# A change to a kernel

A Trainium2 kernel in raw Bass for eight cores. Each change is traced through the code before it is run; then its result is given, and at the end why.

## The inputs

From the reference program:

~~~python
D_MODEL = 1024
BATCH = 1
SEQ = 2048
DEPTH = 1
CHUNK = 64
Q_BLOCK = 128
EPS = 1e-6
FOX_HEADS = 8
FOX_HD = 64
FOX_W = FOX_HEADS * FOX_HD
MLA_HEADS = 8
MLA_NOPE = 64
MLA_ROPE = 32
MLA_V = 64
Q_LORA = 256
KV_LORA = 128
ROPE_THETA = 10000.0
MLA_W = MLA_HEADS * MLA_V
MIX_W = FOX_W + MLA_W
IN_SIZES = (FOX_W, FOX_W, FOX_W, FOX_HEADS, Q_LORA, KV_LORA, MLA_ROPE)
IN_COLS = int(sum(IN_SIZES))
IN_SPLITS = [int(s) for s in np.cumsum(IN_SIZES)[:-1]]
D_FF = 4 * D_MODEL
kernel_name = "hymba_fox_mla_sqrelu_block"
_drawn_inputs = setup_inputs
def setup_inputs(seed: int = 0) -> dict:
    key = jax.random.key(seed)
    ks = jax.random.split(key, 16)
    L = DEPTH
    def w(k, shape, fan_in):
        return jax.random.normal(k, shape, jnp.float32) * fan_in ** -0.5
    def gain(k, shape):
        return 1.0 + 0.05 * jax.random.normal(k, shape, jnp.float32)
    return {
        "x": jax.random.normal(ks[0], (BATCH, SEQ, D_MODEL), jnp.float32),
        "g_mix": gain(ks[1], (L, D_MODEL)),
        "w_in": w(ks[2], (L, D_MODEL, IN_COLS), D_MODEL),
        "b_f": 3.0 + 0.5 * jax.random.normal(ks[3], (L, FOX_HEADS), jnp.float32),
        "g_q": gain(ks[4], (L, Q_LORA)),
        "w_q_up": w(ks[5], (L, Q_LORA, MLA_HEADS * (MLA_NOPE + MLA_ROPE)), Q_LORA),
        "g_kv": gain(ks[6], (L, KV_LORA)),
        "w_kv_up": w(ks[7], (L, KV_LORA, MLA_HEADS * (MLA_NOPE + MLA_V)), KV_LORA),
        "w_o": w(ks[8], (L, MIX_W, D_MODEL), MIX_W),
        "g_mlp": gain(ks[9], (L, D_MODEL)),
        "w_ff1": w(ks[10], (L, D_MODEL, D_FF), D_MODEL),
        "w_ff2": w(ks[11], (L, D_FF, D_MODEL), D_FF),
        "g_final": gain(ks[12], (D_MODEL,)),
    }
def setup_inputs(seed=0):
    import zlib
    import numpy as np
    out = dict(_drawn_inputs(seed))
    spreads = {}
    factors = {'g_mix': 2.825, 'g_q': 8.0, 'g_kv': 8.0, 'g_mlp': 4.827}
    for name, (base, spread) in spreads.items():
        noise = np.random.default_rng([zlib.crc32(name.encode()), seed]).standard_normal(out[name].shape)
        drawn = base * np.exp(spread * noise) if base else spread * noise
        out[name] = __import__('jax').numpy.asarray(drawn.astype(out[name].dtype))
    for name, factor in factors.items():
        out[name] = (out[name] * factor).astype(out[name].dtype)
    return out
~~~

## The kernel

This version passes the check below. Parts that the changes do not touch are left out, as marked.

~~~python
from contextlib import ExitStack
import numpy as np
import concourse.bass as bass
from concourse import mybir
F32 = mybir.dt.float32
F32R = mybir.dt.float32r
BF16 = mybir.dt.bfloat16
ALU = mybir.AluOpType
ACT = mybir.ActivationFunctionType
AX_X = mybir.AxisListType.X
CORES = 8
P = 128
SEQ, D_MODEL, D_FF = 2048, 1024, 4096
HEADS, HD = 8, 64
ROPE = 32
MLA_K = HD + ROPE
CHUNK = 64
EPS = 1e-6
ROPE_THETA = 10000.0
Q_LORA, KV_LORA = 256, 128
KC = D_MODEL // P
OWN = SEQ // CORES
BT = 256
BLOCKS = 1 + SEQ // BT
# ... lines 25 to 32 left out
W_K, W_V = W_HEADS + KV_LORA, W_HEADS + MISC
# ... lines 34 to 57 left out
def project(nc, io, keep, feat, v_dram, aug, fixed):
    with ExitStack() as ctx:
# ... lines 60 to 62 left out
        XC = KC // QTR
# ... lines 64 to 75 left out
        Q_SLOTS, Q_RAW = 3, 2
# ... lines 77 to 80 left out
        square, lanes = sb("square", [P, 2, XC, BT]), sb("lanes", [P, 2, XC, BT])
        rstd, rstd_t = sb("rstd", [P, 2, BT]), sb("rstd_t", [P, BLOCKS, 2])
        var, dev = sb("var", [P, 2, BT]), sb("dev", [P, 2, BT])
        root, rough = sb("root", [P, BT]), sb("rough", [P, BT])
        lat_raw, lat_sq = sb("lat_raw", [P, 2, BT]), sb("lat_sq", [P, 2, BT])
        lat_n = sb("lat_n", [P, BT])
        ql_raw = keep["absorb_raw"][:, :, :].rearrange("p a b -> p (a b)").rearrange("p (i c) -> p i c", i=2)
        ql_sq = sb("ql_sq", [P, 2, BT])
        pack = sb("pack", [P, 2, PACK])
        kr_a, kr_b = sb("kr_a", [P, 2, ROPE]), sb("kr_b", [P, 2, ROPE])
        trig = sb("trig", [P, 2, 2, 2 * ROPE])
# ... lines 92 to 97 left out
        ident, trig_q = keep["ident"], keep["trig_q"]
        banks = [keep["psum"][:, i, :].rearrange("p (a c) -> p a c", a=2) for i in range(8)]
        lat_ps, sum_ps = banks[2], banks[7]
# ... lines 101 to 107 stand in the diff
        x_landed = [sem(f"x_landed{i}") for i in range(QTR)]
        w_landed = [sem(f"w_landed{i}") for i in range(RAW)]
        wq_landed = [sem(f"wq_landed{i}") for i in range(Q_RAW)]
        trig_landed = [sem(f"trig_landed{i}") for i in range(2)]
        x_high, x_ready, squared, summed = sem("x_high"), sem("x_ready"), sem("squared"), sem("summed")
        w_high, w_ready = sem("w_high"), sem("w_ready")
        wq_high, wq_ready = sem("wq_high"), sem("wq_ready")
        plain_done, plain_high = sem("plain_done"), sem("plain_high")
        absorb_high, absorb_split = sem("absorb_high"), sem("absorb_split")
        nq, absorb = absorb_places(keep)
        q_chunk_done, k_done, lat_done, v_done = sem("q_chunk_done"), sem("k_done"), sem("lat_done"), sem("v_done")
        sums_done, var_done, dev_done = sem("sums_done"), sem("var_done"), sem("dev_done")
        rstd_t_done, lat_in, k_read, v_read, q_read = (sem("rstd_t_done"), sem("lat_in"), sem("k_read"),
                                                       sem("v_read"), sem("q_read"))
        lat_squared, q_lat_squared = sem("lat_squared"), sem("q_lat_squared")
# ... lines 123 to 125 left out
        q_split, absorb_landed = sem("q_split"), sem("absorb_landed")
        up_landed, up_high, up_ready = sem("up_landed"), sem("up_high"), sem("up_ready")
        rope_done, rope_in, rope_added = sem("rope_done"), sem("rope_in"), sem("rope_added")
        k_high, k_low = sem("k_high"), sem("k_low")
# ... lines 130 to 132 left out
        PLACE = {n: i for i, n in enumerate([1, 2, 0, *range(3, BLOCKS)])}
        QUARTERS = [(n, q) for q in range(QTR) for n in (1, 2)] + [(n, q) for n in (0, *range(3, BLOCKS)) for q in range(QTR)]
        XI = {x: i for i, x in enumerate(QUARTERS)}
        RINGED = [x for x in QUARTERS if x[1] > 0]
# ... lines 137 to 146 stand in the diff
            return (wk_hi, wk_lo, i, W_K) if i < KC else (wv_hi, wv_lo, i - KC, W_V)
        def rope_raw(r):
            first = 4 * (r // 2) + r % 2
            return keep["q_raw"][2 * ROPE:3 * ROPE, first:first + 3:2, :]
        with nc.Block() as block:
            @block.sync
            def _(sp):
# ... lines 154 to 161 left out
                def load_w(i):
                    if i >= RAW:
                        sp.wait_ge(w_ready, i - RAW + 1)
                    src, width = (io["w_k"][i], W_K) if i < KC else (io["w_v"][i - KC], W_V)
                    sp.dma_start(w_raw[:, i % RAW, 0:width], src).then_inc(w_landed[i % RAW], 16)
                def load_wq(i):
                    if i >= Q_RAW:
                        sp.wait_ge(wq_ready, i - Q_RAW + 1)
                    sp.dma_start(wq_raw[:, i % Q_RAW, :], io["w_q"][i]).then_inc(wq_landed[i % Q_RAW], 16)
# ... lines 171 to 180 left out
                def store_keys(n, b):
                    sp.wait_ge(k_low, 2 * (n - 1) + b + 1)
# ... lines 183 to 185 left out
                def store_values(n, t):
                    sp.wait_ge(v_read, 2 * (n - 1) + t + 1)
                    sp.dma_start(v_dram[:, :, 2 * (n - 1) + t, :].rearrange("h p d -> p h d"),
                                 v_stage[t].rearrange("p g c -> p (g c)").rearrange("p (h d) -> p h d", h=HEADS)
                                 ).then_inc(v_stored[t], 16)
# ... lines 191 to 203 left out
                for q in range(QTR):
                    load_x(0, q)
                load_wq(0)
# ... lines 207 to 225 stand in the diff
                    if n + 1 < BLOCKS:
                        for q in range(QTR):
                            load_x(n + 1, q)
                    else:
# ... lines 230 to 232 left out
                        sp.wait_ge(q_split, 1)
                        sp.dma_start(keep["absorb_raw"][:, :, :], io["w_absorb"]).then_inc(absorb_landed, 16)
# ... lines 235 to 243 left out
                sp.wait_ge(absorb_landed, 16)
                for b in range(2):
                    sp.wait_ge(k_stored[b], 32 * (BLOCKS - 1))
                    sp.wait_ge(v_stored[b], 16 * (BLOCKS - 1))
                    sp.wait_ge(gate_stored[b], 16 * (BLOCKS - 1))
            @block.gpsimd
            def _(pool):
                def add(out, a, b):
                    return nc.gpsimd.tensor_tensor(out, a, b, ALU.add)
                def add_squares(n, q):
# ... lines 254 to 257 left out
                    if q > 1:
                        pool.wait_ge(summed, ADDED[n, q - 1])
                    add(lane, lane, square[:, RING[n, q] % 2]).then_inc(summed, 1)
                    if q == QTR - 1:
                        pool.wait_ge(summed, ADDED[n, q])
                        add(lane[:, 0, :], lane[:, 0, :], lane[:, 1, :]).then_inc(summed, 1)
                def low_keys(n, b):
                    pool.wait_ge(k_high, 2 * (n - 1) + b + 1)
                    nc.gpsimd.tensor_tensor(k_stage[:, b, 1].bitcast(F32R), k_stage[:, b, 1], k_stage[:, b, 0],
                                            ALU.subtract).then_inc(k_low, 1)
# ... lines 268 to 277 left out
                for n in range(3, BLOCKS):
                    if n > 3:
                        low_keys(n - 1, 1)
                    if n + 1 < BLOCKS:
                        for q in range(QTR):
                            add_squares(n + 1, q)
                    else:
                        pool.wait_ge(up_high, 1)
# ... lines 286 to 303 stand in the diff
                    i, place = XI[n, q], PLACE[n]
                    act.wait_ge(x_landed[i % QTR], 16 * (i // QTR + 1))
                    if n in (0, 3):
# ... lines 307 to 311 left out
                    nc.scalar.activation(act_hi[:, place % 2, cols(q, XC), :], x_sb[:, i % QTR, :, :], ACT.Copy
                                         ).then_inc(x_high, 1)
                    if q == 0:
                        if place >= 2:
                            before = ("x", [1, 2, 0, *range(3, BLOCKS)][place - 2])
                            act.wait_ge(sums_done, ORDER[before] + 1)
                        dst = lanes[:, place % 2]
                    else:
                        ring = RING[n, q]
                        if ring >= 2:
                            act.wait_ge(summed, ADDED[RINGED[ring - 2]])
                        dst = square[:, ring % 2]
                    nc.scalar.activation(dst, x_sb[:, i % QTR, :, :], ACT.Square).then_inc(squared, 1)
                def high_weight(i):
# ... lines 326 to 328 left out
                    hi, _, c, width = w_place(i)
                    nc.scalar.activation(hi[:, c, :], w_raw[:, i % RAW, 0:width], ACT.Identity, scale=gains[:, c:c + 1]
                                         ).then_inc(w_high, 1)
                def high_query_weight(c):
                    act.wait_ge(wq_landed[c % Q_RAW], 16 * (c // Q_RAW + 1))
                    if c >= Q_SLOTS:
                        act.wait_ge(q_chunk_done, c - Q_SLOTS + 1)
# ... lines 336 to 344 stand in the diff
                        act.wait_ge(sums_done, ORDER["lat", n - 2] + 1)
                    nc.scalar.activation(lat_sq[:, n % 2, :], lat_raw[:, n % 2, :], ACT.Square).then_inc(lat_squared, 1)
                def values(n, t):
                    act.wait_ge(v_done, 2 * (n - 1) + t + 1)
                    act.wait_ge(rstd_t_done, n)
                    if n > 1:
                        act.wait_ge(v_stored[t], 16 * (n - 1))
                        act.wait_ge(turned, n - 1)
                    else:
                        act.wait_ge(w_ready, 2 * KC)
                    scale = rstd_t[:, n, t:t + 1]
                    nc.scalar.activation(pack[:, t, GATE0:PACK], v_ps[t][:, 0, HALF // 2:HALF // 2 + MISC], ACT.Identity,
                                         scale=scale)
                    nc.scalar.activation(v_stage[t], v_ps[t][:, :, 0:HALF // 2], ACT.Identity, scale=scale).then_inc(v_read, 1)
                def high_keys(n, b):
                    act.wait_ge(k_read, 2 * (n - 1) + b + 1)
                    nc.scalar.activation(k_stage[:, b, 0].bitcast(F32R), k_stage[:, b, 1], ACT.Copy).then_inc(k_high, 1)
                def gates(n):
                    if n == 1:
                        act.wait_ge(const_landed, 16 * 7)
                    act.wait_ge(turned, n)
                    nc.scalar.activation(keep["krs"][0:GATE0, cols(n - 1, BT)], turn_ps[0:GATE0, :], ACT.Copy)
                    if n > 1:
                        act.wait_ge(gate_done, n - 1)
                    steps = ((gate_z, turn_ps[rows, :], ACT.Identity, 1.0, bias[rows, :]),
                             (gate_e, gate_z[rows, :], ACT.Abs, 1.0, 0.0),
                             (gate_e, gate_e[rows, :], ACT.Exp, -1.0, 0.0),
                             (gate_l, gate_e[rows, :], ACT.Ln, 1.0, 1.0))
                    for k, (dst, src, func, scale, add) in enumerate(steps):
                        op = nc.scalar.activation(dst[rows, :], src, func, scale=scale, bias=add)
                        if k == 0:
                            op.then_inc(turn_read, 1)
                            act.wait_ge(turn_read, n)
                        elif k < 3:
                            op.then_inc(gate_step, 1)
                            act.wait_ge(gate_step, 2 * (n - 1) + k)
                        else:
                            op.then_inc(gate_log, 1)
                for kind, *which in FIRST_LOADS:
# ... lines 384 to 423 stand in the diff
                            high(n + 1, q)
                    else:
# ... lines 426 to 448 stand in the diff
                nc.vector.memset(ones[:, :], 1.0)
                nc.vector.memset(carry[:, :], 0.0).then_inc(consts_set, 1)
                def low(n, q):
# ... lines 452 to 454 left out
                    nc.vector.tensor_tensor(act_lo[:, place % 2, cols(q, XC), :], x_sb[:, i % QTR, :, :], hi, ALU.subtract
                                            ).then_inc(x_ready, 1)
                def low_weight(i):
                    dve.wait_ge(w_high, i + 1)
                    hi, lo, c, width = w_place(i)
                    nc.vector.scalar_tensor_tensor(lo[:, c, :], w_raw[:, i % RAW, 0:width], gains[:, c:c + 1],
                                                   hi[:, c, :].bitcast(F32), ALU.mult, ALU.subtract).then_inc(w_ready, 1)
                def low_query_weight(c):
                    dve.wait_ge(wq_high, c + 1)
                    nc.vector.scalar_tensor_tensor(wq[1][c % Q_SLOTS], wq_raw[:, c % Q_RAW, :], gains[:, c:c + 1],
                                                   wq[0][c % Q_SLOTS].bitcast(F32), ALU.mult, ALU.subtract).then_inc(wq_ready, 1)
                def variance(norm):
                    kind, _ = norm
# ... lines 468 to 480 stand in the diff
                    link(nc.vector.tensor_tensor(out, root[:, :], rough[:, :], ALU.mult))
                def norm_tokens(n):
                    inverse(("x", n), rstd[:, PLACE[n] % 2, :])
                def by_token(n):
                    if n == 1:
                        dve.wait_ge(const_landed, 16 * 7)
                    for t in range(2):
                        op = nc.vector.tensor_tensor_reduce(junk[:, :], rstd[:, PLACE[n] % 2, cols(t, P)], ident[:, :], 1.0,
                                                            0.0, ALU.mult, ALU.max, rstd_t[:, n, t:t + 1])
                        if t == 0:
                            link(op)
                        else:
                            op.then_inc(rstd_t_done, 1)
                            dve.wait_ge(rstd_t_done, n)
                def read_latent(n):
                    dve.wait_ge(lat_done, n)
                    if n > 2:
                        dve.wait_ge(lat_squared, n - 2)
                    src = lat_ps[:, int(n == 2), :]
                    nc.vector.tensor_tensor(lat_raw[:, n % 2, :], src, rstd[:, PLACE[n] % 2, :], ALU.mult).then_inc(lat_in, 1)
                def rotary_key(n):
                    dve.wait_ge(v_read, 2 * n)
                    dve.wait_ge(trig_landed[n % 2], 16 * ((n + 1) // 2))
                    raw, angle, half = pack[:, :, TURNED:PACK], trig[:, n % 2, :, :], ROPE // 2
                    hi, lo, again = (pack[:, :, cols(k, ROPE)] for k in range(3))
                    nc.vector.tensor_tensor(kr_a[:, :, :], raw, angle[:, :, 0:ROPE], ALU.mult)
                    nc.vector.tensor_tensor(kr_b[:, :, 0:half], raw[:, :, half:], angle[:, :, ROPE:ROPE + half], ALU.mult)
                    link(nc.vector.tensor_tensor(kr_b[:, :, half:], raw[:, :, 0:half], angle[:, :, ROPE + half:], ALU.mult))
                    link(nc.vector.tensor_tensor(kr_a[:, :, :], kr_a[:, :, :], kr_b[:, :, :], ALU.add))
                    link(nc.vector.tensor_copy(hi.bitcast(F32R), kr_a[:, :, :]))
                    nc.vector.tensor_copy(again, hi)
                    nc.vector.tensor_tensor(lo, kr_a[:, :, :], hi, ALU.subtract).then_inc(roped, 1)
                    dve.wait_ge(roped, n)
                def read_keys(n, b):
# ... lines 515 to 519 left out
                    nc.vector.tensor_tensor(k_stage[:, b, 1], k_ps(n, b)[:, :, :], wide(rstd[:, PLACE[n] % 2, :], 2),
                                            ALU.mult).then_inc(k_read, 1)
                def rotate(r):
                    b, odd = divmod(r, 2)
                    if odd == 0:
                        dve.wait_ge(rope_done, b + 1)
                    if r >= 2:
                        dve.wait_ge(rope_added, r - 1)
                    for k, out in enumerate((rope_raw(r), square[2 * ROPE:3 * ROPE, r % 2])):
                        src = rope_ps[b][odd * 2 * ROPE + k * ROPE:odd * 2 * ROPE + (k + 1) * ROPE, :, :]
                        last = nc.vector.scalar_tensor_tensor(out, src, MLA_K ** -0.5, wide(trig_q[cols(k, ROPE), :], 2),
                                                              ALU.mult, ALU.mult)
                    last.then_inc(rope_in, 1)
                def read_queries():
# ... lines 534 to 536 left out
                    nc.vector.tensor_tensor(ql_raw[:, :, :], q_ps[2][:, :, :], wide(r, 2), ALU.mult).then_inc(q_read, 1)
                    for b in range(2):
                        for odd in range(2):
                            heads = slice(4 * b + odd, 4 * b + odd + 3, 2)
                            nc.vector.scalar_tensor_tensor(q_raw[0:HD, heads, :], q_ps[b][cols(odd, HD), :, :], HD ** -0.5,
                                                           wide(r[0:HD], 2), ALU.mult, ALU.mult).then_inc(q_read, 1)
# ... lines 543 to 548 left out
                def norm_query():
# ... lines 550 to 554 left out
                    nc.vector.tensor_tensor(lo[:, :, :], ql_raw[:, :, :], hi[:, :, :].bitcast(F32), ALU.subtract
                                            ).then_inc(q_split, 1)
                    dve.wait_ge(q_split, 1)
                def gate_sums(n):
                    dve.wait_ge(gate_log, n)
                    if n > 2:
                        dve.wait_ge(gate_stored[n % 2], 32 * ((n - 1) // 2))
                    link(nc.vector.scalar_tensor_tensor(gate_l[rows, :], gate_z[rows, :], 0.0, gate_l[rows, :], ALU.min,
                                                        ALU.subtract))
                    link(nc.vector.tensor_tensor_scan(gate_c[rows, :], gate_l[rows, :], gate_l[rows, :], carry[rows, 0:1],
                                                      ALU.add, ALU.bypass))
                    nc.vector.tensor_copy(carry[rows, :], gate_c[rows, BT - 1:BT])
                    link(nc.vector.tensor_copy(gate_hi[rows, n % 2, :], gate_c[rows, :]))
                    nc.vector.tensor_tensor(gate_lo[rows, n % 2, :], gate_c[rows, :], gate_hi[rows, n % 2, :].bitcast(F32),
# ... lines 569 to 611 stand in the diff
                variance(("x", 3))
                norm_tokens(3)
                by_token(3)
                for n in range(3, BLOCKS):
                    if n > 3:
                        read_keys(n - 1, 1)
                    read_latent(n)
# ... lines 619 to 642 stand in the diff
                                                   nq[0][:, cols(b, 2), :].bitcast(F32), ALU.mult, ALU.subtract)
            @block.tensor
            def _(pe):
# ... lines 646 to 667 left out
                def query_up(out, m):
                    for i in range(2):
                        op = product(out, [w[:, i, cols(m, P)] for w in up],
                                     [q[:, i, :] for q in (keep["ql_hi"], keep["ql_lo"])], i == 0, i == 1)
                    return op
                def sum_over(norm, parts):
                    i = ORDER[norm]
                    if i > 0:
                        pe.wait_ge(var_done, i)
# ... lines 677 to 679 left out
                def sums(n):
                    pe.wait_ge(summed, TOTALED[n])
                    sum_over(("x", n), [lanes[:, PLACE[n] % 2, 0, :]])
                def latent_sums(n):
                    pe.wait_ge(lat_squared, n)
                    sum_over(("lat", n), [lat_sq[:, n % 2, :]])
                def turn(n):
                    pe.wait_ge(roped, n)
                    pe.wait_ge(lat_in, max(n, 2))
                    if n > 1:
                        pe.wait_ge(turn_read, n - 1)
# ... lines 691 to 697 stand in the diff
                        pe.wait_ge(k_read, 2)
                    if n == 3 and t == 0:
                        pe.wait_ge(q_read, 1)
# ... lines 701 to 716 stand in the diff
                            if c == KC - 1 and m % 2 == 1:
                                last.then_inc(k_done, 1)
# ... lines 719 to 737 stand in the diff
                        last = product(q_ps[m // 2][:, m % 2, :], [w[c % Q_SLOTS][:, cols(m, P)] for w in wq], acts(0, c),
                                       c == 0 and m % 2 == 0, c == KC - 1, True)
                    last.then_inc(q_chunk_done, 1)
                sums(3)
                for n in range(3, BLOCKS):
                    pe.wait_ge(x_ready, XI[n, QTR - 1] + 1)
                    pe.wait_ge(lat_in, n - 1)
                    pe.wait_ge(turn_read, n - 1)
                    for c in range(KC):
# ... lines 747 to 757 stand in the diff
                        pe.wait_ge(k_read, 2 * (n - 2) + b + 1)
                        for m in (2 * b, 2 * b + 1):
                            for c in range(KC):
                                last = k_part(n, m, c)
                        last.then_inc(k_done, 1)
                        if b == 0:
# ... lines 764 to 779 stand in the diff
def absorb_places(keep):
    w_nq, w_abs = HEADS // 2 * OWN, HEADS // 2 * P
# ... lines 782 to 784 left out
def fox(nc, io, keep, feat, v_dram, aug, fixed):
    with ExitStack() as ctx:
# ... lines 787 to 799 left out
        sums = q_raw[:, 4:8, :]
# ... lines 801 to 813 left out
        nq, absorb = absorb_places(keep)
# ... lines 815 to 829 left out
        before = [("max", 0, k) for k in range(6)] + [("row", 0, 0)]
# ... lines 831 to 854 left out
        rope_raw = q_raw[2 * ROPE:3 * ROPE, :, :]
# ... lines 856 to 862 left out
        with nc.Block() as block:
# ... lines 864 to 894 left out
            def _(pool):
# ... lines 896 to 902 left out
                nc.gpsimd.tensor_tensor(qb[0:HD, heads, :], q_raw[0:HD, heads, :], qa[0:HD, heads, :].bitcast(F32),
                                        ALU.subtract).then_inc(q_ready, 1)
                pool.wait_ge(q_ready, 2)
                rest = qr[2 * ROPE:3 * ROPE, heads, :]
                nc.gpsimd.tensor_copy(rest, rope_raw[:, heads, :]).then_inc(qr_step, 1)
                pool.wait_ge(qr_step, 2)
                nc.gpsimd.tensor_tensor(rest, rope_raw[:, heads, :], rest.bitcast(F32), ALU.subtract).then_inc(qr_ready, 1)
                pool.wait_ge(qr_ready, 2)
            @block.scalar
            def _(act):
                def repeat_keys(h):
                    act.wait_ge(k_landed[h % 2], 32 * (h // 2 + 1))
                    nc.scalar.activation(kb[0:HD, h % 2, :], ka[0:HD, h % 2, :].bitcast(F32), ACT.Copy).then_inc(kb_ready, 1)
# ... lines 916 to 934 left out
                def turn_queries(half):
                    act.wait_ge(q_high, half + 1)
                    heads = cols(half, GROUP)
                    nc.scalar.activation(qb[HD:P, heads, :], qa[0:HD, heads, :].bitcast(F32), ACT.Copy).then_inc(q_turned, 1)
# ... lines 939 to 945 left out
                nc.scalar.activation(by_parity(qabs_hi, 0), absorbed(0), ACT.Copy).then_inc(abs_high, 1)
# ... lines 947 to 949 left out
                nc.scalar.activation(by_parity(qabs_hi, 1), absorbed(1), ACT.Copy).then_inc(abs_high, 1)
# ... lines 951 to 967 left out
            def _(dve):
                link = Chain(dve, dve_step)
                def low_absorbed(g):
                    dve.wait_ge(abs_high, g + 1)
                    nc.vector.tensor_tensor(by_parity(qabs_lo, g), absorbed(g), by_parity(qabs_hi, g).bitcast(F32),
                                            ALU.subtract).then_inc(abs_ready, 1)
                def rotary_rest(half):
                    heads = cols(half, GROUP)
                    rest = qr[2 * ROPE:3 * ROPE, heads, :]
                    nc.vector.tensor_copy(rest, rope_raw[:, heads, :]).then_inc(qr_step, 1)
                    dve.wait_ge(qr_step, half + 1)
                    nc.vector.tensor_tensor(rest, rope_raw[:, heads, :], rest.bitcast(F32), ALU.subtract).then_inc(qr_ready, 1)
                def split_queries(half):
# ... lines 981 to 983 left out
                    nc.vector.tensor_tensor(qb[0:HD, heads, :], q_raw[0:HD, heads, :], qa[0:HD, heads, :].bitcast(F32),
                                            ALU.subtract).then_inc(q_ready, 1)
                def read(x):
                    kind, h, k = x
# ... lines 988 to 1039 left out
            def _(pe):
# ... lines 1041 to 1044 left out
                def score_chunk(x):
                    kind, h, k = x
# ... lines 1047 to 1152 left out
def latent(nc, io, keep, o_hi, o_lo):
    with ExitStack() as ctx:
# ... lines 1155 to 1179 left out
        cleared, added, summed = sem("cleared"), sem("added"), sem("summed")
# ... lines 1181 to 1189 left out
        with nc.Block() as block:
# ... lines 1191 to 1197 left out
            def _(pool):
# ... lines 1199 to 1202 left out
                nc.gpsimd.tensor_tensor(o_lo[:, 0:4, :], keep["q_raw"][:, 0:4, :], o_hi[:, 0:4, :].bitcast(F32),
                                        ALU.subtract).then_inc(fox_ready, 1)
            @block.scalar
            def _(act):
# ... lines 1207 to 1215 left out
                def copy_output(g, t):
# ... lines 1217 to 1219 left out
                    nc.scalar.activation(o_sb[:, t, :], o_ps[:, t, :], ACT.Copy).then_inc(copied, 1)
# ... lines 1221 to 1223 left out
                nc.scalar.activation(wv[0][:, :, :], wv_raw[:, :, :], ACT.Copy).then_inc(wv_high, 1)
                for i in range(NU):
# ... lines 1226 to 1228 left out
                    if i == FOX_AT - 2:
                        act.wait_ge(fox_normed, 1)
                        nc.scalar.activation(o_hi[:, 0:4, :], keep["q_raw"][:, 0:4, :], ACT.Copy).then_inc(fox_high, 1)
                    if i in SPLIT_AT:
                        k = SPLIT_AT.index(i)
                        act.wait_ge(weights_landed, 16 * W_RAW)
                        nc.scalar.activation(w_hi[:, k // 2, cols(k % 2, HALF)], keep["w_raw"][:, k // 2, cols(k % 2, HALF)],
                                             ACT.Copy).then_inc(w_high, 1)
# ... lines 1237 to 1239 left out
            def _(dve):
                link = Chain(dve, dve_step)
# ... lines 1242 to 1260 left out
                def norm(g, t, k):
# ... lines 1262 to 1336 left out
def finish(nc, io, keep, o_hi, o_lo, out):
    with ExitStack() as ctx:
# ... lines 1339 to 1381 left out
        normed, up_done, up_high, up_ready = sem("normed"), sem("up_done"), sem("up_high"), sem("up_ready")
# ... lines 1383 to 1385 left out
        summed, factor_done, y_done, final_in, dev_in, dev_done = (
            sem("summed"), sem("factor_done"), sem("y_done"), sem("final_in"), sem("dev_in"), sem("dev_done"))
# ... lines 1388 to 1393 left out
        with nc.Block() as block:
# ... lines 1395 to 1485 left out
            def _(dve):
                link = Chain(dve, dve_step)
                def low_weight(i):
                    dve.wait_ge(w_high, i + 1 - W_SPLIT)
                    nc.vector.tensor_tensor(w_lo[i % RING], raw[:, i % RAW, :], w_hi[i % RING].bitcast(F32),
                                            ALU.subtract).then_inc(w_ready, 1)
# ... lines 1492 to 1565 left out
                def last_inverse(t):
                    var, dev, r, a = (small[:, k, t:t + 1] for k in (VAR2, DEV2, ROOT2, ROUGH2))
# ... lines 1568 to 1675 left out
        keep = {"psum": kept.enter_context(nc.psum_tensor("psum", [P, 8, HALF], F32))}
# ... lines 1677 to 1741 left out
def kernel(**inputs):
# ... lines 1743 to 1781 left out
    for core in range(CORES):
# ... lines 1783 to 1785 left out
    io = {k: nc.dram_tensor(k, v.shape, mybir.dt.from_np(v.dtype), kind="ExternalInput").ap() for k, v in maps[0].items()}
# ... lines 1787 to 1790 left out
    for core in range(CORES):
        out[core::CORES] = results[core]["out"]
    return out[None]
~~~

## The check

Each version is built for the chip and then run in the instruction-level simulator with its race detector on. The run must end, and the outputs must be finite and agree with the reference within bounds. A version can fail by a data race, a semaphore race, a deadlock, NaN or inf, wrong values, a read of memory that it has not written, or a refusal by the build. The simulator fills memory that was never written with NaN and refuses most reads of bytes that still belong to an earlier tile. The race detector takes semaphore waits and drains, with what follows from them, as order. Queue order serves between TensorE's matmuls and transposes, except in the row-tile case below; on another engine it does not order a compute instruction's write after an earlier compute instruction's read, whatever the distance. It also counts as data races, when nothing orders them, two engines on one PSUM bank and 32-partition quadrant, reads included; two matmuls from different row tiles of one tiling mode into one bank and quadrant; and two Pool instructions in which different Q7 cores both read or both write the same 16 partitions, the cores being counted from each operand's start partition. A wait on an engine's compute instruction covers its earlier compute instructions. Most reads of SBUF or PSUM bytes last written under another tensor's name are refused, padding included.

## Change 1, to the kernel above

~~~diff
--- before.py
+++ after.py
@@ -101,7 +101,7 @@
         turn_ps = lat_ps[0:TURNED, 1, :]
         v_ps = [keep["psum"][:, 3 + 2 * t:5 + 2 * t, :] for t in range(2)]
         q_ps = [banks[0], banks[1], banks[3]]
-        rope_ps, plain_ps = (banks[3], banks[5]), (banks[4], banks[6])
+        rope_ps, plain_ps = (banks[3], banks[4]), (banks[5], banks[6])
         def k_ps(n, b):
             return banks[5 + b] if n == 1 else banks[b]
         gains_landed, const_landed, consts_set = sem("gains_landed"), sem("const_landed"), sem("consts_set")
@@ -137,10 +137,14 @@
         RING = {x: i for i, x in enumerate(RINGED)}
         ADDED = {x: i + 1 + sum(q == QTR - 1 for _, q in RINGED[:i]) for x, i in RING.items()}
         TOTALED = {n: ADDED[n, QTR - 1] + 1 for n in PLACE}
-        NORMS = [("x", 1), ("x", 2), ("lat", 1), ("lat", 2), ("x", 0), ("x", 3), ("q", 0), ("lat", 3)]
-        for n in range(4, BLOCKS):
-            NORMS += [("x", n), ("lat", n)]
+        QUERY_NORM = 5
+        NORMS = [("x", 1), ("x", 2), ("lat", 1), ("lat", 2), ("x", 0)]
+        for n in range(3, BLOCKS):
+            NORMS += [("x", n)] + [("q", 0)] * (n == QUERY_NORM) + [("lat", n)]
         ORDER = {norm: i for i, norm in enumerate(NORMS)}
+        DEVIATIONS = [("x", 1), ("x", 2), ("lat", 1), ("lat", 2), ("x", 0), ("x", 3)]
+        for n in range(3, BLOCKS):
+            DEVIATIONS += [("q", 0)] * (n == QUERY_NORM) + [("lat", n)] + [("x", n + 1)] * (n + 1 < BLOCKS)
         FIRST_LOADS = [x for c in range(KC) for x in (("x", *QUARTERS[c]), ("w", c))]
         rows = slice(GATE0, GATE0 + HEADS)
         def w_place(i):
@@ -207,19 +211,20 @@
                 load_wq(1)
                 for b in range(2):
                     store_keys(1, b)
+                store_values(1, 0)
                 load_wq(2)
-                store_values(1, 0)
                 load_wq(3)
                 store_values(1, 1)
                 for q in range(QTR):
                     load_x(3, q)
+                load_wq(4)
+                store_values(2, 0)
                 for b in range(2):
                     store_keys(2, b)
-                load_wq(4)
-                for t in range(2):
-                    store_values(2, t)
+                store_values(2, 1)
+                load_wq(5)
                 store_gates(1)
-                for i in range(5, KC):
+                for i in range(6, KC):
                     load_wq(i)
                 for n in range(3, BLOCKS):
                     load_trig(n)
@@ -286,18 +291,20 @@
                         nc.gpsimd.tensor_tensor(up_lo_flat, keep["work_raw"][:, :], up_hi_flat.bitcast(F32), ALU.subtract
                                                 ).then_inc(up_ready, 1)
                     low_keys(n, 0)
+                pool.wait_ge(k_low, 2 * (BLOCKS - 1) - 1)
+                for r in range(4):
+                    pool.wait_ge(rope_in, r + 1)
+                    if r >= 2:
+                        pool.wait_ge(rope_added, r - 1)
+                    out = rope_raw(r)
+                    nc.gpsimd.tensor_tensor(out, out, square[2 * ROPE:3 * ROPE, r % 2], ALU.add).then_inc(rope_added, 1)
+                pool.wait_ge(rope_added, 4)
                 low_keys(BLOCKS - 1, 1)
                 pool.wait_ge(k_low, 2 * (BLOCKS - 1))
-                for r in range(4):
-                    if r == 2:
-                        pool.wait_ge(rope_added, 2)
-                        pool.wait_ge(absorb_high, 1)
-                        nc.gpsimd.tensor_tensor(absorb[1], keep["absorb_raw"][:, :, :], absorb[0].bitcast(F32), ALU.subtract
-                                                ).then_inc(absorb_split, 1)
-                        pool.wait_ge(absorb_split, 1)
-                    pool.wait_ge(rope_in, r + 1)
-                    out = rope_raw(r)
-                    nc.gpsimd.tensor_tensor(out, out, square[2 * ROPE:3 * ROPE, r % 2], ALU.add).then_inc(rope_added, 1)
+                pool.wait_ge(absorb_high, 1)
+                nc.gpsimd.tensor_tensor(absorb[1], keep["absorb_raw"][:, :, :], absorb[0].bitcast(F32), ALU.subtract
+                                        ).then_inc(absorb_split, 1)
+                pool.wait_ge(absorb_split, 1)
             @block.scalar
             def _(act):
                 def high(n, q):
@@ -336,9 +343,9 @@
                     nc.scalar.activation(wq[0][c % Q_SLOTS], wq_raw[:, c % Q_RAW, :], ACT.Identity, scale=gains[:, c:c + 1]
                                          ).then_inc(wq_high, 1)
                 def deviation(norm):
-                    i = ORDER[norm]
-                    act.wait_ge(var_done, i + 1)
-                    nc.scalar.activation(dev[:, i % 2, :], var[:, i % 2, :], ACT.Sqrt).then_inc(dev_done, 1)
+                    act.wait_ge(var_done, ORDER[norm] + 1)
+                    kind = int(norm[0] != "x")
+                    nc.scalar.activation(dev[:, kind, :], var[:, kind, :], ACT.Sqrt).then_inc(dev_done, 1)
                 def latent_square(n):
                     act.wait_ge(lat_in, n)
                     if n > 2:
@@ -384,40 +391,40 @@
                     (high if kind == "x" else high_weight)(*which)
                 for i in range(KC, 2 * KC):
                     high_weight(i)
-                deviation(("x", 1))
+                    if i == KC + 2:
+                        deviation(("x", 1))
                 deviation(("x", 2))
-                for n in (1, 2):
-                    latent_square(n)
                 high_query_weight(0)
                 high_query_weight(1)
                 for b in range(2):
                     high_keys(1, b)
-                high_query_weight(2)
+                for n in (1, 2):
+                    latent_square(n)
                 for t in range(2):
                     values(1, t)
                 for q in range(QTR):
                     high(0, q)
-                deviation(("lat", 1))
+                    if q == 1:
+                        deviation(("lat", 1))
+                high_query_weight(2)
                 for b in range(2):
                     high_keys(2, b)
                 values(2, 0)
                 gates(1)
+                values(2, 1)
                 deviation(("lat", 2))
-                deviation(("x", 0))
-                values(2, 1)
                 for q in range(QTR):
                     high_query_weight(Q_SLOTS + q)
                     high(3, q)
+                    if q == 1:
+                        deviation(("x", 0))
                 for c in range(Q_SLOTS + QTR, KC):
                     high_query_weight(c)
+                gates(2)
+                deviation(("x", 3))
                 for n in range(3, BLOCKS):
                     if n > 3:
                         high_keys(n - 1, 1)
-                    else:
-                        gates(2)
-                        deviation(("x", 3))
-                        act.wait_ge(q_read, 1)
-                        nc.scalar.activation(ql_sq[:, :, :], ql_raw[:, :, :], ACT.Square).then_inc(q_lat_squared, 1)
                     latent_square(n)
                     if n + 1 < BLOCKS:
                         for q in range(QTR):
@@ -426,23 +433,26 @@
                         act.wait_ge(up_landed, 16)
                         act.wait_ge(k_done, 2 * (n - 1))
                         nc.scalar.activation(up_hi_flat, keep["work_raw"][:, :], ACT.Copy).then_inc(up_high, 1)
-                    if n == 3:
+                    if n == QUERY_NORM - 1:
+                        act.wait_ge(q_read, 1)
+                        nc.scalar.activation(ql_sq[:, :, :], ql_raw[:, :, :], ACT.Square).then_inc(q_lat_squared, 1)
+                    values(n, 0)
+                    if n == QUERY_NORM:
                         deviation(("q", 0))
-                    for t in range(2):
-                        values(n, t)
-                    deviation(("lat", n))
+                    values(n, 1)
                     high_keys(n, 0)
                     gates(n)
+                    deviation(("lat", n))
                     if n + 1 < BLOCKS:
                         deviation(("x", n + 1))
                 high_keys(BLOCKS - 1, 1)
                 act.wait_ge(k_done, 2 * (BLOCKS - 1))
-                act.wait_ge(absorb_landed, 16)
-                nc.scalar.activation(absorb[0], keep["absorb_raw"][:, :, :], ACT.Copy).then_inc(absorb_high, 1)
                 for b in range(2):
                     act.wait_ge(plain_done, b + 1)
                     nc.scalar.activation(nq[0][:, cols(b, 2), :], plain_ps[b][:, :, :], ACT.Copy, scale=MLA_K ** -0.5
                                          ).then_inc(plain_high, 1)
+                act.wait_ge(absorb_landed, 16)
+                nc.scalar.activation(absorb[0], keep["absorb_raw"][:, :, :], ACT.Copy).then_inc(absorb_high, 1)
             @block.vector
             def _(dve):
                 link = Chain(dve, dve_step)
@@ -468,13 +478,13 @@
                     i = ORDER[norm]
                     dve.wait_ge(sums_done, i + 1)
                     width = {"x": D_MODEL, "lat": KV_LORA, "q": Q_LORA}[kind]
-                    nc.vector.tensor_scalar(var[:, i % 2, :], sum_ps[:, i % 2, :], 1.0 / width, EPS, ALU.mult, ALU.add
-                                            ).then_inc(var_done, 1)
+                    nc.vector.tensor_scalar(var[:, int(kind != "x"), :], sum_ps[:, i % 2, :], 1.0 / width, EPS, ALU.mult,
+                                            ALU.add).then_inc(var_done, 1)
                 def inverse(norm, out):
-                    i = ORDER[norm]
-                    dve.wait_ge(dev_done, i + 1)
-                    v = var[:, i % 2, :]
-                    link(nc.vector.reciprocal(root[:, :], dev[:, i % 2, :]))
+                    kind = int(norm[0] != "x")
+                    dve.wait_ge(dev_done, DEVIATIONS.index(norm) + 1)
+                    v = var[:, kind, :]
+                    link(nc.vector.reciprocal(root[:, :], dev[:, kind, :]))
                     link(nc.vector.tensor_tensor(rough[:, :], root[:, :], root[:, :], ALU.mult))
                     link(nc.vector.tensor_tensor(rough[:, :], rough[:, :], v, ALU.mult))
                     link(nc.vector.tensor_scalar(rough[:, :], rough[:, :], -0.5, 1.5, ALU.mult, ALU.add))
@@ -569,43 +579,50 @@
                                             ALU.subtract).then_inc(gate_done, 1)
                     dve.wait_ge(gate_done, n)
                 def norm_of_latent(n):
-                    variance(("lat", n))
                     inverse(("lat", n), lat_n[:, :])
                     norm_latent(n)
                 dve.wait_ge(consts_set, 1)
                 dve.wait_ge(gains_landed, 16)
                 for kind, *which in FIRST_LOADS:
                     (low if kind == "x" else low_weight)(*which)
-                for i in range(KC, 2 * KC):
+                for i in range(KC, KC + 3):
                     low_weight(i)
                 variance(("x", 1))
-                variance(("x", 2))
+                for i in range(KC + 3, KC + 5):
+                    low_weight(i)
                 norm_tokens(1)
                 by_token(1)
-                read_latent(1)
+                for i in range(KC + 5, 2 * KC):
+                    low_weight(i)
+                variance(("x", 2))
                 for b in range(2):
                     read_keys(1, b)
                 norm_tokens(2)
                 by_token(2)
-                read_latent(2)
-                for c in range(Q_SLOTS):
+                for n in (1, 2):
+                    read_latent(n)
+                for c in range(2):
                     low_query_weight(c)
                 for b in range(2):
                     read_keys(2, b)
                 for q in range(QTR):
                     low(0, q)
+                    if q == 1:
+                        variance(("lat", 1))
+                low_query_weight(2)
                 rotary_key(1)
                 norm_of_latent(1)
-                norm_of_latent(2)
+                variance(("lat", 2))
                 gate_sums(1)
-                variance(("x", 0))
-                norm_tokens(0)
-                rotary_key(2)
                 for q in range(QTR):
                     low_query_weight(Q_SLOTS + q)
                     low(3, q)
+                    if q == 0:
+                        rotary_key(2)
+                        variance(("x", 0))
                 for c in range(Q_SLOTS + QTR, KC):
                     low_query_weight(c)
+                norm_tokens(0)
                 read_queries()
                 dve.wait_ge(q_chunk_done, KC)
                 nc.vector.memset(keep["krs"][GATE0:P, :].bitcast(F32), 1.0)
@@ -619,24 +636,29 @@
                     if n + 1 < BLOCKS:
                         for q in range(QTR):
                             low(n + 1, q)
-                    gate_sums(n - 1)
-                    if n == 3:
+                    norm_of_latent(n - 1)
+                    if n == QUERY_NORM:
                         variance(("q", 0))
                         inverse(("q", 0), lat_n[:, :])
                         norm_query()
+                    gate_sums(n - 1)
                     rotary_key(n)
-                    norm_of_latent(n)
+                    variance(("lat", n))
+                    if n + 1 == BLOCKS:
+                        dve.wait_ge(summed, TOTALED[n])
+                        for r in range(2):
+                            rotate(r)
                     read_keys(n, 0)
                     if n + 1 < BLOCKS:
                         variance(("x", n + 1))
                         norm_tokens(n + 1)
                         by_token(n + 1)
                 n = BLOCKS - 1
+                for r in range(2, 4):
+                    rotate(r)
+                norm_of_latent(n)
                 gate_sums(n)
                 read_keys(n, 1)
-                dve.wait_ge(summed, TOTALED[n])
-                for r in range(4):
-                    rotate(r)
                 for b in range(2):
                     dve.wait_ge(plain_high, b + 1)
                     nc.vector.scalar_tensor_tensor(nq[1][:, cols(b, 2), :], plain_ps[b][:, :, :], MLA_K ** -0.5,
@@ -691,7 +713,7 @@
                     for t in range(2):
                         op = nc.tensor.transpose(turn_ps[:, cols(t, P)], pack[:, t, 0:TURNED], ident[:, :])
                     op.then_inc(turned, 1)
-                def values(n, t, between=None):
+                def values(n, t):
                     if n > 1:
                         pe.wait_ge(v_read, 2 * (n - 2) + t + 1)
                     if n == 1 and t == 1:
@@ -701,16 +723,27 @@
                     for c in range(KC):
                         if n == 1 and t == 0:
                             pe.wait_ge(w_ready, KC + c + 1)
-                        if c == KC // 2 and between is not None:
-                            sums(between)
                         last = v_part(n, t, c)
                     last.then_inc(v_done, 1)
+                def queries_up():
+                    pe.wait_ge(up_ready, 1)
+                    pe.wait_ge(q_split, 1)
+                    pe.wait_ge(v_read, 2 * (BLOCKS - 1) - 1)
+                    for t in range(2):
+                        for m in (2 * t, 2 * t + 1):
+                            last = query_up(rope_ps[t][:, m % 2, :], 4 + m)
+                        last.then_inc(rope_done, 1)
+                    pe.wait_ge(v_read, 2 * (BLOCKS - 1))
+                    for m in range(4):
+                        last = query_up(plain_ps[m // 2][:, m % 2, :], m)
+                        if m % 2 == 1:
+                            last.then_inc(plain_done, 1)
                 pe.wait_ge(consts_set, 1)
                 for c in range(KC):
                     pe.wait_ge(w_ready, c + 1)
                     pe.wait_ge(x_ready, XI[2, c // XC] + 1)
-                    if c == KC - 1:
-                        sums(1)
+                    if c >= KC - 2:
+                        sums(c - (KC - 3))
                     for n in (1, 2):
                         for m in range(4):
                             last = k_part(n, m, c, True)
@@ -719,19 +752,20 @@
                         last = lat_part(n, c, True)
                         if c == KC - 1:
                             last.then_inc(lat_done, 1)
-                sums(2)
                 values(1, 0)
                 values(1, 1)
                 latent_sums(1)
                 values(2, 0)
                 turn(1)
                 latent_sums(2)
-                values(2, 1, between=0)
+                values(2, 1)
                 pe.wait_ge(k_read, 4)
                 pe.wait_ge(v_read, 3)
                 for c in range(KC):
                     pe.wait_ge(wq_ready, c + 1)
                     pe.wait_ge(x_ready, XI[0, c // XC] + 1)
+                    if c == 2:
+                        sums(0)
                     if c == KC // 2:
                         turn(2)
                     for m in range(W_Q // P):
@@ -747,11 +781,13 @@
                         last = lat_part(n, c)
                     last.then_inc(lat_done, 1)
                     values(n, 0)
-                    if n == 3:
+                    if n == QUERY_NORM:
                         pe.wait_ge(q_lat_squared, 1)
                         sum_over(("q", 0), [ql_sq[:, i, :] for i in range(2)])
                     values(n, 1)
                     latent_sums(n)
+                    if n + 1 == BLOCKS:
+                        queries_up()
                     for b in range(2):
                         if n == 3:
                             pe.wait_ge(q_read, 5)
@@ -764,16 +800,6 @@
                             turn(n)
                             if n + 1 < BLOCKS:
                                 sums(n + 1)
-                pe.wait_ge(up_ready, 1)
-                pe.wait_ge(v_read, 2 * (BLOCKS - 1))
-                for t in range(2):
-                    for m in (2 * t, 2 * t + 1):
-                        last = query_up(rope_ps[t][:, m % 2, :], 4 + m)
-                    last.then_inc(rope_done, 1)
-                for m in range(4):
-                    last = query_up(plain_ps[m // 2][:, m % 2, :], m)
-                    if m % 2 == 1:
-                        last.then_inc(plain_done, 1)
 UNIT = 4
 UNITS = KT // UNIT
 MAX_CHUNKS = [(1, 0, None), (1, 1, None), (1, 2, 0), (1, 3, HALF), (0, 0, 0), (0, 1, HALF)]
~~~

### Trace

1. Hunks, in the diff's order.
- `rope_ps` becomes banks 3 and 4, `plain_ps` banks 5 and 6.
- `NORMS` is reordered, with the query norm at block 5, and `DEVIATIONS` is added.
- SP reorders stores and `load_wq`.
- Pool adds the rotary halves after `low_keys(8, 0)`; the absorb split goes last.
- ACT `deviation` and DVE `variance`/`inverse` index `var` and `dev` by kind instead of `i % 2`.
- ACT prologue and loop are reordered, and absorb follows plain.
- DVE prologue: value weights are interleaved with norms, `read_latent(1)` and `(2)` are paired, and `norm_of_latent(n-1)` is delayed into iteration n. Rotates 0 and 1 move into iteration 8.
- PE: `between` is dropped, `sums(2)` moves into the first chunk loop, `sums(0)` goes to c == 2, and `queries_up` goes into iteration 8.

2. Norm order. `NORMS` is x1, x2, l1, l2, x0, x3, l3, x4, l4, x5, q0, l5, x6 and so on to l8 at index 17. PE issues `sums(c - (KC - 3))`: c=6 gives 1 and c=7 gives 2. Then come l1, l2, x0 and x3, then per block l(n) and x(n+1), with q0 between x5 and l5. DVE `variance` and ACT `deviation` follow the same sequence. `DEVIATIONS` comes out identical. The counts agree.

3. Is `var[:, 0]` overwritten while still needed? `variance(("x", 2))` comes after `norm_tokens(1)`, which waited `dev_done` 1 (the ACT read) and linked its own reads. x0 follows `norm_tokens(2)`, and x3 follows `norm_tokens(0)`. For kind 1, l2 follows `norm_of_latent(1)`, l3 follows `norm_of_latent(2)`, and q0 in block 5 follows `norm_of_latent(4)` and is inverted before `variance(("lat", 5))`. `dev` is safe because each sqrt waits on the newer `var_done`. This closes.

4. Delayed latent. In iteration n, `read_latent(n)` writes `lat_raw[n % 2]` and `norm_of_latent(n-1)` reads the other slot. Slot n-2 was consumed in iteration n-1. `rstd` slots go by PLACE: 1→0, 2→1, 0→0, 3→1. `norm_tokens(0)` follows `read_latent(1)` and `read_keys(1, b)` with links between. This closes.

5. Start, for deadlock. PE c=7 runs `sums(2)`, waiting `var_done` 1. DVE reaches `variance(("x", 1))` after `low_weight(10)`, and ACT's `deviation` comes after `high_weight(10)`. PE c=6 supplies `sums(1)` with `w_ready` 7 and `x_ready` 8. There is no cycle in these lines. `by_token(1)` now waits `const_landed` before `low_weight(13)`. Whether SP issues the constants behind a `load_w` that needs a later `w_ready` depends on `RAW` and on left-out lines, so nothing is claimed.

6. What ordered bank 2 in the prologue? `lat_ps` is `banks[2]`. Block 1 uses half 0 and block 2 half 1 (`src = lat_ps[:, int(n == 2), :]`). On PE, at c = 7, the loop `for n in (1, 2)` issues four key products with `k_done` on odd m, then `last = lat_part(n, c, True)` with `then_inc(lat_done, 1)`. The sequence is: block 1 keys (`k_done` 1, 2), latent 1 (`lat_done` 1), block 2 keys (`k_done` 3, 4), latent 2 (`lat_done` 2). Latent 2 writes bank 2 after `lat_done` has reached 1.

7. DVE `read_latent(1)` waits only `lat_done` 1 and reads bank 2. Does an earlier DVE wait cover latent 2? Before the change, `variance(("x", 2))` preceded `read_latent(1)` and waited `sums_done` 2. `sums(2)` stood after the whole chunk loop, so that wait covered latent 2 (matmuls complete in program order). After the change `sums(2)` is issued at the head of c = 7, before either block's latent part, so `sums_done` 2 covers neither.

8. The remaining waits between `by_token(1)` and `read_latent(1)`, one at a time.
- `low_weight` 13 to 15 wait on ACT's `w_high`.
- `read_keys(1, b)` takes block 1's keys, whose `k_done` 1 and 2 precede even latent 1; its leading lines are left out.
- `norm_tokens(2)` waits `dev_done` 2, an ACT sqrt of a variance from `sums(2)`.
- `by_token(2)` waits only its own results.

No printed wait reaches `lat_done` 2 or `k_done` 4 before the read; `read_latent(2)` and `read_keys(2, b)` come later. PE does not wait for DVE either: `lat_part(2, 7)` follows block 2's keys with no printed wait on `lat_in`. The pair is unordered.

9. Does it count, given disjoint columns? The Trainium skill's PSUM page says two engines on the same bank and 32-partition quadrant collide even at disjoint columns, reads included. Both touch bank 2 over shared partitions. The time spent on norms and key reads may separate them in practice, but between these two engines the detector takes only waits and drains, with what follows from them, as order. This is a fault.

10. Middle. PE `sums(0)` at c=2 needs `var_done` 4 and `wq_ready` 3. `variance(("lat", 2))` follows `turn(1)` and `latent_sums(2)` on PE without needing the query loop. DVE issues `rotary_key(2)` after `low(3, 0)`, before PE's `turn(2)` at c=4. SP's `load_wq(5)` needs `wq_ready` 4, and the DVE op behind that follows `gate_sums(1)`, which needs no later store. No cycle is seen.

11. Tail. `queries_up` waits `v_read` 15 before banks 3 and 4, and 16 before banks 5 and 6. Those are exactly `v_ps[0]` and `v_ps[1]` of block 8. Rotates 0 and 1 read bank 3 after `rope_done` 1, while PE writes bank 4 or later. They write `square` only after `summed` reached `TOTALED[8]`. Rotate 2 waits `rope_added` 1, and Pool gives it after `low_keys(8, 0)`, whose `k_read` 15 DVE issues before rotate 2. Absorb writes still come after `k_done` 16. The tail closes.

12. Weighing. Bank assignments, norm indices and the tail hold. The fault met first is the lost order between the PE write of block 2's latent and the DVE read of block 1's latent in bank 2, because `sums(2)` was moved ahead of both. Left-out lines of `read_keys` could cover it only with a stronger wait than block 1's keys need. The forecast is a data race in the form of a PSUM bank conflict.

Verdict before the run: it fails with a data race (chance of passing: 10 in 100).

### Result

The version failed with a data race.

~~~text
PsumBankConflict: PSUM bank conflict (core 0): DVE READ(psum) and the earlier PE WRITE(psum) both use PSUM bank 2, partitions 0-31, and nothing orders them: the earlier instruction is PE instruction #242 and engine DVE is only synchronized with PE instructions through #227.
Prior Instruction I-1972 :  PE Matmult out=[dt.float32@psum_set+1280:[[4096, 128], [1, 256]]] in=[dt.float32r@k_work_hi_set+3840:[[4096, 128], [1, 256]], dt.float32r@p_wk_lo_set+4992:[[5120, 128], [1, 128]]] start_tensor_calc=False stop_tensor_calc=True tile_size=(128, 128) tile_position=(0, 0)  update:S[p_lat_done]++1
Current Instruction I-1070 : DVE TensorTensor wait:S[p_lat_done]>=1 out=[dt.float32@p_lat_raw_set+256:[[512, 128], [1, 256]]] in=[dt.float32@psum_set+1024:[[4096, 128], [1, 256]], dt.float32@p_rstd_set:[[512, 128], [1, 256]]] op=AluOpType.mult  update:S[p_lat_in]++1
~~~

## Trying a fix

Steps 6 to 8 found this: PE #242, a 256-column matmul at `psum` offset 1280 (half 1 of bank 2) with `p_lat_done` ++1, is block 2's last latent product; the DVE read at 1024 waits only `p_lat_done` 1 and knows PE through #227. The read must wait for count 2.

~~~diff
--- before.py
+++ after.py
@@ -504,5 +504,5 @@
                             dve.wait_ge(rstd_t_done, n)
                 def read_latent(n):
-                    dve.wait_ge(lat_done, n)
+                    dve.wait_ge(lat_done, max(n, 2))
                     if n > 2:
                         dve.wait_ge(lat_squared, n - 2)
~~~

Count 2 of `lat_done` comes with block 2's last latent product, so both reads of bank 2 follow every write of it there. PE reaches that product needing only `var_done` 1 and weights and activations already split, so no cycle arises; the third latent waits `lat_in` 2, so its increment is ordered. `turn(1)` already waits `lat_in` 2. The remaining risk is a hidden fault in the many reordered lines, some left out, around the tail or `dev` slots. Chance of passing: 82 in 100.

The patched version passed the check.

The run confirms that waiting for both first latents restores the order and that no second fault shows; it was not run on a chip. The patch cures the fault and keeps all of the change, giving up only the overlap of block 1's latent read with block 2's products. The forecast's "needing only `var_done` 1 and weights and activations already split" is too narrow: PE also waits for `consts_set` and, in `sums`, for `summed`.

## Why change 1 failed

The deciding rule, in the check's text and the Trainium skill's PSUM page, is that two engines may not use one bank and quadrant at once, disjoint columns and reads included. Before the change, `variance(("x", 2))` stood ahead of the read and `sums(2)` behind the whole chunk loop, which gave the order. A run on a chip would be harmed if the accesses overlapped: an error status and mostly wrong data for the reader.

The trace in hindsight. The forecast before the first run was right, and steps 6 to 8 decided it. Step 5 left open the place of the constant loads, and steps 8 and 12 the hidden first lines of `read_keys`; the message shows that those lines supply no covering wait. The patched version keeps the norm order, the query loop, the tail and the constant wait and passes, so in the simulator those parts hold, as steps 2, 3, 10 and 11 said, and the question of step 5 closes without a deadlock. Nothing about timing on a chip is settled.

To carry over. When an instruction is moved earlier in its engine's order, list every wait that relied on its completion and recheck which of that engine's accesses those waits used to cover. In PSUM this includes accesses to disjoint columns of one bank and quadrant.
